# A change to a kernel

A Trainium2 kernel in raw Bass. Each change is traced through the code before it is run; then its result is given, and at the end why.

## The inputs

From the reference program:

~~~python
D_MODEL = 1024
BATCH = 1
SEQ = 256
DEPTH = 1
PLE_DIM = 256
D_FF = 2816
MLA_HEADS = 8
MLA_NOPE = 64
MLA_ROPE = 32
MLA_QK = MLA_NOPE + MLA_ROPE
MLA_V = 64
MLA_Q_RANK = 256
MLA_KV_RANK = 128
ROPE_THETA = 10000.0
DIFF_HEADS = 4
DIFF_QK = 64
DIFF_V = 2 * DIFF_QK
MIX_WIDTH = MLA_HEADS * MLA_V + DIFF_HEADS * DIFF_V
IN_SIZES = (MLA_Q_RANK, MLA_KV_RANK, MLA_ROPE,
            DIFF_HEADS * 2 * DIFF_QK, DIFF_HEADS * 2 * DIFF_QK, DIFF_HEADS * DIFF_V)
N_IN = sum(IN_SIZES)
IN_OFFSETS = [int(v) for v in np.cumsum(IN_SIZES)[:-1]]
Q_BLOCK = 128
EPS = 1e-6
DEPTH_2 = 2
N_EVEN = (DEPTH_2 + 1) // 2
N_ODD = DEPTH_2 // 2
HG_HEADS = 4
HG_DK = 128
HG_DV = 128
HG_WIDTH = HG_HEADS * HG_DK
HG_CHUNK = 32
CV_CH = D_MODEL - HG_HEADS * HG_DV
CV_K = 31
IN_COLS = 4 * HG_WIDTH + 2 * CV_CH
POOL_WINDOWS = (2, 4, 8, 16)
POOL_GROUPS = len(POOL_WINDOWS)
POOL_CH = D_MODEL // POOL_GROUPS
MEM_LEN = 256
XA_HEADS = 4
XA_DH = D_MODEL // XA_HEADS
LN_EPS = 1e-5
RMS_EPS = 1e-6
def setup_inputs(seed=0):
    out = dict(first_inputs(seed))
    for name, value in second_inputs(seed + 1).items():
        if name != "x":
            out[name + "_2"] = value
    return out
def setup_inputs(seed=0):
    import zlib
    import numpy as np
    out = dict(_drawn_inputs(seed))
    spreads = {}
    factors = {'g_ffn1': 5.415,
     'g_mix': 3.133,
     'g_q_lat': 8.0,
     'g_kv_lat': 8.0,
     'g_mla_q': 8.0,
     'g_mla_k': 8.0,
     'g_diff_q': 6.005,
     'g_diff_k': 6.309,
     'g_diff_sub': 5.774,
     'g_ffn2': 7.943,
     'g_ple_in': 8.0,
     'b_ple_gate': 8.0,
     'g_ple_out': 6.263,
     'lb_param_2': 6.795,
     'mem_ln_g_2': 8.0,
     'mem_ln_b_2': 5.492,
     'hg_norm_g_2': 8.0,
     'cv_b_2': 64.0,
     'cv_ln_g_2': 64.0,
     'cv_ln_b_2': 64.0,
     'pool_scale_2': 8.0}
    for name, (base, spread) in spreads.items():
        noise = np.random.default_rng([zlib.crc32(name.encode()), seed]).standard_normal(out[name].shape)
        drawn = base * np.exp(spread * noise) if base else spread * noise
        out[name] = __import__('jax').numpy.asarray(drawn.astype(out[name].dtype))
    for name, factor in factors.items():
        out[name] = (out[name] * factor).astype(out[name].dtype)
    return out
~~~

## The kernel

This version passes the check below. Parts that the changes do not touch are left out, as marked.

~~~python
import math
from contextlib import ExitStack
import numpy as np
import concourse.bass as bass
from concourse import mybir
F32 = mybir.dt.float32
F32R = mybir.dt.float32r
I32 = mybir.dt.int32
ALU = mybir.AluOpType
ACT = mybir.ActivationFunctionType
AX_X = mybir.AxisListType.X
P = 128
S = 256
D = 1024
# ... lines 15 to 20 left out
HG_HEADS, HG_CHUNK = 4, 32
NCHUNK = S // HG_CHUNK
CV_CH, CV_K = 512, 31
CC = CV_CH // P
POOL_WINDOWS = (2, 4, 8, 16)
BAND = P + max(POOL_WINDOWS)
# ... lines 27 to 30 left out
SCALE_MLA = (NOPE + ROPE) ** -0.5
SCALE_DIFF = DIFF_QK ** -0.5
SCALE_XA = (D // XA_HEADS) ** -0.5
# ... lines 34 to 36 left out
BLK = TILES * P
# ... lines 38 to 40 left out
AHEAD = 2
LATER = RAW - 4
WARM = 10
HALF = D // 2
FFN_W = (512,) * 5 + (256,)
FFN_LO = (2,) * 5 + (1,)
FFN_LO_ALL = sum(FFN_LO)
# ... lines 48 to 56 left out
LAT = Q_RANK + KV_RANK + ROPE
# ... lines 58 to 60 left out
QK = NOPE + ROPE
# ... lines 62 to 64 left out
LAYOUT = [("ffn1", FFN_BLOCKS), ("w_in", 12), ("kvup", 1), ("w_dv", 4), ("mem0a", 2), ("qup", 2), ("mem0c", 14),
          ("w_out", 8), ("ffn2", 4), ("ple_proj", 2), ("ffn2b", FFN_BLOCKS - 4), ("mem1a", 2), ("ple_gate", 8), ("ab_in", 20), ("ab_g", 4), ("mem1b", 4), ("ab_out", 8), ("mem1c", 2), ("xa_q0", 8), ("xa_o0", 8),
          ("ffn3", FFN_BLOCKS - AHEAD), ("mem1d", 2), ("pool", 2), ("mem1e", 6),
          ("xa_q1", 8), ("xa_o1", 8), ("ffn4", FFN_BLOCKS - AHEAD)]
FIRST = {}
COUNT = dict(LAYOUT)
NB = 0
# ... lines 72 to 78 stand in the diff
FIRST_CUT = (0, FIRST_W + HALF, FIRST_W + BLK + 2 * S, FIRST_W + BLK + 6 * S)
def first_x(c):
    return 8 + c * S + (0 if c < 2 else BLK)
# ... lines 82 to 87 left out
def slot_before(b):
    c = b - 1
    while c >= 0 and (c in WHOLE or parts_of(c) != parts_of(b) - RING):
# ... lines 91 to 94 left out
for _name, _cols in [("g_ffn1", 8), ("g_mix", 8), ("g_q_lat", 2), ("g_kv_lat", 1), ("g_mla_q", 1), ("g_mla_k", 1),
                     ("g_diff_q", 1), ("g_diff_k", 1), ("lambda", 4), ("g_diff_sub", 1), ("g_ffn2", 8), ("g_ple_in", 8),
                     ("b_ple", 8), ("g_ple_out", 8), ("lb", 12), ("mem_g", 8), ("mem_b", 8), ("hg_g", 4), ("cv_b", 4),
                     ("cv_g", 4), ("cv_lnb", 4), ("rope_q", 2 * ROPE), ("rope_k", 2 * ROPE), ("ln_g", 48), ("ln_b", 48), ("cv_w", CC * CV_K)]:
# ... lines 99 to 136 left out
def build(nc, x_d, first_d, mem_d, pT, prm_d, id_d, cst_d, late_d, row_d, w_d, out):
    with ExitStack() as ctx:
# ... lines 139 to 166 left out
        ARENA = 10368
        arena = sb("arena", [P, ARENA])
# ... lines 169 to 188 left out
        def col(name, k=0, n=1, rows=P):
            return prm[0:rows, PRM[name] + k:PRM[name] + k + n]
# ... lines 191 to 193 left out
        def flat(ap):
            return ap.rearrange("p a b -> p (a b)")
# ... lines 196 to 217 left out
        sq_b, _ = region(s4, 2, 512)
        lat_sqs, _ = region(s4, 2, LAT)
        sq_q, _ = region(ARENA - 8 * 2 * QK, 2, 2, 4 * QK)
        d_out, _ = region(at, 4, S)
        spare = flat(kv_mem[:, 2:4, :])
# ... lines 223 to 236 left out
        ahead_raw, _ = region(at, AHEAD, BLK)
        ahead_hi = [flat(h_hi[:, 4 * k:4 * k + 4, :]) for k in range(AHEAD)]
        ahead_lo = [flat(h_lo[:, 4 * k:4 * k + 4, :]) for k in range(AHEAD)]
        sg, _ = region(0, 2, 512)
        hf, _ = region(2 * 512, 2, 512)
# ... lines 242 to 246 left out
        UB = S + CV_K - 1
        NG = HG_HEADS * NCHUNK
        ub, at = region(0, CC, UB)
        conv, at = region(at, CC, S)
        ag, at = region(at, CC, S)
        s0 = at
        logf, at = region(at, HG_HEADS, S)
        eb, _ = region(s0, HG_HEADS, S)
        sc, _ = region(s0, 2, 512)
# ... lines 256 to 258 left out
        ho_sq_buf, _ = region(s1, 2, HALF)
        s2 = at
        hk, at = region(at, HG_HEADS, S)
        hq, at = region(at, HG_HEADS, S)
        hv, at = region(at, 2, 512)
        s3 = at
# ... lines 265 to 270 stand in the diff
        def state_of(h, n):
            return state[h % 2][:, n // 2, n % 2, :]
        xq = q_mla
        first, _ = region(18 * S, FIRST_CUT[-1])
        first_w = first[:, FIRST_W:FIRST_W + BLK]
        late, _ = region(28 * S, 4 * (BAND + P) + D)
# ... lines 277 to 282 left out
        def sems(names):
            return [sem(n) for n in names.split()]
        x_in = [sem(f"x_in{k}") for k in range(2)]
        first_in = [sem(f"first_in{k}") for k in range(3)]
        mem_in, p_in, prm_in, cst_in, out_done, ones_set = sems("mem_in p_in prm_in cst_in out_done ones_set")
        f_sg, f_h, f_t, f_hh, f_hl = sems("f_sg f_h f_t f_hh f_hl")
        xt_ready, xt_ps, ss_ready, rs_ready, dg_ready, rb_ps, rb_ready = sems(
            "xt_ready xt_ps ss_ready rs_ready dg_ready rb_ps rb_ready")
        raw_in = [sem(f"raw_in{k}") for k in range(RAW)]
        hi_ready, lo_ready, block_done, vec_chain = sems("hi_ready lo_ready block_done vec_chain")
        res_ready, xh_ready, xl_ready, y_ready, na_ready, nd_ready, xn_ready, y_row, over_alpha = sems(
            "res_ready xh_ready xl_ready y_ready na_ready nd_ready xn_ready y_row over_alpha")
        proj_sq, var_ready, lat_norm, lat_t, lat_hi, lat_lo, v_up, vup_evac, dv_evac = sems(
            "proj_sq var_ready lat_norm lat_t lat_hi lat_lo v_up vup_evac dv_evac")
        dq_sum, dq_n, dq_t, diff_evac, dk_n, dk_t = sems(
            "dq_sum dq_n dq_t diff_evac dk_n dk_t")
        f_gu, k_n, kr_n, k_t, k_evac, q_rot, q_t, q_up = sems("f_gu k_n kr_n k_t k_evac q_rot q_t q_up")
        mem_stat, mem_xn, mem_t, mem_g, mem_hi, mem_lo, mem_evac = sems("mem_stat mem_xn mem_t mem_g mem_hi mem_lo mem_evac")
        lam_prod, lam_ps, le_ready, bias_in, lb_ready = sems("lam_prod lam_ps le_ready bias_in lb_ready")
        s_ps, s_biased, s_max, s_exp, s_prob, t_ps, t_copy, o_ps = sems("s_ps s_biased s_max s_exp s_prob t_ps t_copy o_ps")
        mla_hi, mla_lo, do_sq, do_stat, do_rows, do_bc, do_n, do_hi, do_lo = sems(
            "mla_hi mla_lo do_sq do_stat do_rows do_bc do_n do_hi do_lo")
        pin_hi, pin_lo, pp_evac, pp_sqr, pp_sum, pp_stat, pp_var, gate_z, gate_sig = sems(
            "pin_hi pin_lo pp_evac pp_sqr pp_sum pp_stat pp_var gate_z gate_sig")
        ag_sig, u_ready, f_sig, f_ready, k_ready, logf_ready, b_ready, q_evac, v_copy = sems(
            "ag_sig u_ready f_sig f_ready k_ready logf_ready b_ready q_evac v_copy")
        e_ready, hk_ready = sems("e_ready hk_ready")
        sc_ps, sc_ready, kend_ps, kend_tr, ds_ps, st_ready, ho_ps, ho_sq, rooted, hy_t = sems(
            "sc_ps sc_ready kend_ps kend_tr ds_ps st_ready ho_ps ho_sq rooted hy_t")
        g_silu, hy_f, hy_hi, hy_lo = sems("g_silu hy_f hy_hi hy_lo")
        conv_done, conv_ps, conv_stat, conv_na, conv_nd, conv_t, conv_ln, cy_hi, cy_lo = sems(
            "conv_done conv_ps conv_stat conv_na conv_nd conv_t conv_ln cy_hi cy_lo")
        xq_evac, xo_hi, xo_lo, late_in, pool_w, pool_ps, pool_hi, pool_lo, zt_ps = sems(
# ... lines 316 to 321 stand in the diff
        ROOT = {name: k + 1 for k, name in enumerate(ROOTS)}
        FFN3, FFN4 = FIRST["ffn3"] - AHEAD, FIRST["ffn4"] - AHEAD
        AHEAD_AT = {FIRST["xa_q0"] + 4: (0, FIRST["mem1c"]), FIRST["xa_q1"] + 4: (1, FIRST["mem1e"])}
        FILL = {v: n for v, n in ((0, 0), (1, 8), (2, 16), (3, 24), (4, 32), (5, 40), (6, 44), (8, 54), (9, 58))}
# ... lines 326 to 328 left out
        NX = len(XH_PART)
        X_PART = [k for k, (a, b) in enumerate(XH_PART) for _ in range(a, b)]
# ... lines 331 to 334 left out
        Y_LAST = {v: [FIRST[name] + at for at in ats] for v, name, ats in (
            (1, "ffn1", (62, 65)), (2, "w_out", (3, 7)), (3, "ffn2b", (58, 61)))}
        MIX_READ = {c: FIRST["w_out"] + 5 + i for i, pair in enumerate(OUT_K) for c in pair}
        FREE = {1: FIRST["ffn1"] + 60, "mix": FIRST["mem0a"], 3: FIRST["ffn2b"] + 56, 4: FIRST["ab_in"],
                "hy": FIRST["mem1b"], "xo0": FIRST["xa_o0"], "xo1": FIRST["xa_o1"]}
# ... lines 340 to 342 left out
        Z_DONE = {v: (b0 + h0, b0 + last) for v, b0, h0, last in (
            (5, FIRST["ab_out"], 5, 7), (6, FIRST["xa_o0"], 4, 7), (7, FFN3, 62, 65), (9, FIRST["xa_o1"], 4, 7), (10, FFN4, 62, 65))}
# ... lines 345 to 398 left out
        def _(sp):
# ... lines 400 to 405 left out
            for b in range(4, NB):
# ... lines 407 to 430 left out
                if b - LATER == FIRST["ffn3"] + 8:
                    sp.wait_ge(block_done, FIRST["xa_q0"])
# ... lines 433 to 443 left out
        def _(pool):
# ... lines 445 to 468 left out
            nc.gpsimd.memset(ub[:, :, 0:CV_K - 1], 0.0).then_inc(ones_set, 1)
            nc.gpsimd.memset(go_on[:, :, :], 1.0).then_inc(ones_set, 1)
            pool.wait_ge(ones_set, 4)
            nc.gpsimd.memset(flat(go_on).rearrange("p (g s) -> p g s", s=HG_CHUNK)[:, :, 0:1], 0.0).then_inc(ones_set, 1)
# ... lines 473 to 489 left out
        def _(act):
            nb = [0]
            def part_hi(b):
# ... lines 493 to 495 left out
                if FIRST["pool"] <= b < FIRST["pool"] + 2:
                    act.wait_ge(pool_w, b - FIRST["pool"] + 1)
                nc.scalar.activation(w_hi[:, slot(b), :], w_raw[:, b % RAW, :], ACT.Copy).then_inc(hi_ready, 1)
# ... lines 499 to 501 left out
            def blk():
                behind(nb[0])
                nb[0] += 1
                return nb[0] - 1
            def done(b):
                act.wait_ge(block_done, b + 1)
            def x_hi_of(v, lo=0, hi=DC):
                for c in range(lo, hi):
# ... lines 510 to 516 left out
                    nc.scalar.activation(x_hi[:, c, :], turned_x(v, c), ACT.Copy, scale=col(GAIN[v], c)).then_inc(xh_ready, 1)
# ... lines 518 to 523 left out
            def embedding(k):
                done(FIRST["ple_proj"] + k // 2)
                w = slice(2 * k, 2 * k + 2)
                nc.scalar.activation(flat(pp[:, w, :]), PB[PP_BANK[k]][:, :], ACT.Copy).then_inc(pp_evac, 1)
                nc.scalar.activation(flat(pp_sq[:, w, :]), PB[PP_BANK[k]][:, :], ACT.Square).then_inc(pp_sqr, 1)
# ... lines 529 to 535 left out
            def memory_gain(h):
                for c in range(4 * h, 4 * h + 4):
                    act.wait_ge(mem_t, c // 2 + 1)
                    nc.scalar.activation(mem_f[:, c, :], half(2 + c // 2 % 2, c), ACT.Identity, scale=col("mem_g", c),
                                         bias=col("mem_b", c)).then_inc(mem_g, 1)
            def memory_hi():
                for k in range(4):
                    w = slice(2 * k, 2 * k + 2)
                    act.wait_ge(mem_g, 2 * k + 2)
                    nc.scalar.activation(m_hi[:, w, :], mem_f[:, w, :], ACT.Copy).then_inc(mem_hi, 1)
# ... lines 546 to 551 left out
            def token_ffn(f, b0):
                b1 = b0 + (2 if f == 1 else 0)
                def sig(n):
# ... lines 555 to 563 left out
                    for t in range(2):
                        if n == 5 and t:
                            done(b1 + ffn_place("G", n, 3))
                        scale = rs_tok[2 * f][:, t:t + 1] if f < 2 else 1.0
                        nc.scalar.activation(sg[:, t, 0:w], PB[t][:, 0:w], ACT.Silu, scale=scale).then_inc(f_sg, 1)
                def hidden_hi(n):
                    for k in range(FFN_LO[n]):
                        act.wait_ge(f_t, FFN_LO_ALL * f + 2 * n + k + 1)
                        j = 2 * k + (4 if n == 5 else 0)
                        nc.scalar.activation(flat(h_hi[:, j:j + 2, :]), PB[2 + k][:, :], ACT.Copy).then_inc(f_hh, 1)
# ... lines 574 to 628 left out
            def ln_norm(v, t):
                act.wait_ge(rs_ready, 2 * LN[v] + t + 1)
                nc.scalar.activation(x_part(0, t, 1), quarters(PB[Z_BANK[v][0][t]][:, :]), ACT.Identity, scale=ln_r[:, t:t + 1],
                                     bias=ln_m[:, t:t + 1]).then_inc(na_ready, 1)
            def ln_x(v, t, lo=0, hi=DC):
                s = slice(t * P, (t + 1) * P)
                for c in range(lo, hi):
                    act.wait_ge(xt_ps, 12 + 4 * LN[v] + 2 * t + c // 4 + 1)
                    nc.scalar.activation(xs[:, c, 0, s], turned_n(v, c, t), ACT.Identity, scale=col("ln_g", LN_COL[v] + c),
                                         bias=col("ln_b", LN_COL[v] + c)).then_inc(xn_ready, 1)
                    for a, b in XH_PART:
                        if v in (6, 9) and c % 2 and a // 2 == c // 2:
                            act.wait_ge(xn_ready, XN[v] + DC * t + b)
                            nc.scalar.activation(x_hi[:, a:b, s], xs[:, a:b, 0, s], ACT.Copy).then_inc(xh_ready, 1)
            def x_pair(v, k):
                for c in (2 * k, 2 * k + 1):
                    nc.scalar.activation(xs[:, c, 0, :], half(T_BANK[v][k], c), ACT.Identity, scale=col("ln_g", LN_COL[v] + c),
                                         bias=col("ln_b", LN_COL[v] + c)).then_inc(xn_ready, 1)
            def ln_x_all(v, lo, hi):
                for k in range(lo, hi):
# ... lines 649 to 652 left out
                    nc.scalar.activation(x_hi[:, w, :], xs[:, w, 0, :], ACT.Copy).then_inc(xh_ready, 1)
            def mem_blocks(l, lo, hi):
                for m in range(lo, hi):
                    b = nb[0]
                    kind, k, i = fill(l, m)
                    if kind == "k":
                        done(b)
                        nc.scalar.activation(k_mem[l][:, k, :], k_bank(l, k)[:, 0:S], ACT.Copy).then_inc(mem_evac, 1)
                    elif i == 3:
                        done(b)
                        for t in range(2):
                            nc.scalar.activation(v_mem[l][:, t, k * HALF:(k + 1) * HALF], v_bank(l, k)[t][:, :], ACT.Copy, scale=1.0 / ALPHA
                                                 ).then_inc(mem_evac, 1)
                    blk()
            def exponentials(n, head):
# ... lines 668 to 673 left out
                else:
                    scale = SCALE_MLA if head[0] == "mla" else SCALE_XA
                    act.wait_ge(t_ps, n - 1)
                    for t in range(2):
                        ins = nc.scalar.activation(e_buf(n)[:, 0, t, :], half(n % 2, t), ACT.Exp,
                                                   bias=mx[:, t:t + 1], scale=scale, accum_out=sm[:, t:t + 1])
                ins.then_inc(s_exp, 1)
            def turned(n):
                act.wait_ge(t_ps, n + 1)
                nc.scalar.activation(flat(pt_buf(n)), PB[2 + n % 2][:, :], ACT.Copy).then_inc(t_copy, 1)
            def head_out(n, head):
# ... lines 685 to 687 left out
                if kind == "diff":
                    nc.scalar.activation(d_out[:, h, :], o[:, 0:S], ACT.Copy)
                    nc.scalar.activation(xs[:, h, 1, :], o[:, 0:S], ACT.Square).then_inc(do_sq, 1)
                elif kind == "mla":
# ... lines 692 to 694 left out
                    nc.scalar.activation(x_hi[r, h // 2, :], o[r, 0:S], ACT.Copy).then_inc(mla_hi, 1)
                else:
                    if h == 0:
                        act.wait_ge(block_done, FREE[f"xo{l}"])
                    nc.scalar.activation(x_hi[:, 2 * h:2 * h + 2, :], o[:, :].rearrange("p (c s) -> p c s", s=S),
                                         ACT.Copy).then_inc(xo_hi, 1)
            def memory_attention(l):
                n0 = NH + XA_HEADS * l
                steps = {1: "h", 3: "e0", 5: "e1 t0", 6: "e2 t1", 7: "t2 o0 o1 e3 b t3 o2 b b o3 b b"}
                for c in range(DC):
                    blk()
                    for s in steps.get(c, "").split():
# ... lines 707 to 709 left out
                        if s == "h":
                            act.wait_ge(ahead_in, 16 * AHEAD * (l + 1))
                            for k in range(AHEAD):
                                nc.scalar.activation(ahead_hi[k], ahead_raw[:, k, :], ACT.Copy).then_inc(ahead_h, 1)
# ... lines 714 to 718 left out
                            turned(n0 + i)
                        else:
                            head_out(n0 + i, XA[l][i])
# ... lines 722 to 729 stand in the diff
            def first_hi(c):
                nc.scalar.activation(x_hi[:, c, :], first[:, first_x(c):first_x(c) + S], ACT.Copy, scale=first[:, c:c + 1]).then_inc(xh_ready, 1)
            for k in range(2):
# ... lines 733 to 736 left out
                nc.scalar.activation(w_hi[:, 0, w], first_w[:, w], ACT.Copy).then_inc(hi_ready, 1)
# ... lines 738 to 747 left out
            token_ffn(0, FIRST["ffn1"])
# ... lines 749 to 752 left out
            for _ in range(4):
# ... lines 754 to 764 left out
            for k, (a, n) in enumerate(LAT_PARTS):
                for t in range(2):
                    nc.scalar.activation(lat_n[:, t, a:a + n], PB[4 + t][:, a:a + n], ACT.Copy,
                                         scale=lat_r[:, 2 * k + t:2 * k + t + 1]).then_inc(lat_norm, 1)
            blk()
            blk()
            for c, name in ((2, "g_kv_lat"), (0, "g_q_lat"), (1, "g_q_lat")):
                act.wait_ge(lat_t, 1)
                nc.scalar.activation(h_hi[:, c, :], half(4 + c // 2, c), ACT.Copy, scale=col(name, c % 2)).then_inc(lat_hi, 1)
# ... lines 774 to 782 left out
            for t in range(2):
                nc.scalar.activation(v_mla[:, t, :], PB[2 + t][:, :], ACT.Copy).then_inc(vup_evac, 1)
# ... lines 785 to 788 left out
            for j in range(2):
                act.wait_ge(dq_t, j + 1)
                nc.scalar.activation(flat(dq[:, 2 * j:2 * j + 2, :]), PB[6 + j][:, :], ACT.Copy, scale=g_q_scaled).then_inc(diff_evac, 1)
            for _ in range(3):
                blk()
            for j in range(2):
                act.wait_ge(dk_t, j + 1)
                nc.scalar.activation(flat(dk[:, 2 * j:2 * j + 2, :]), PB[j][:, :], ACT.Copy, scale=col("g_diff_k")).then_inc(diff_evac, 1)
            done(blk())
            for t in range(2):
                nc.scalar.activation(dv[:, t, :], PB[2 + t][:, :], ACT.Copy, scale=rs_tok[1][:, t:t + 1]).then_inc(dv_evac, 1)
# ... lines 800 to 806 left out
            def heads_evac(dst, gain, bank, j, turned_in, signal):
                act.wait_ge(turned_in, j + 1)
                nc.scalar.activation(flat(dst[0:QK, 2 * j:2 * j + 2, :]), PB[bank][0:QK, :], ACT.Copy, scale=col(gain, rows=QK)
# ... lines 810 to 818 left out
            for i in range(NH + 2):
# ... lines 820 to 828 left out
                if i == 13:
                    for h in range(DIFF_HEADS):
                        act.wait_ge(do_n, h + 1)
                        nc.scalar.activation(x_hi[:, 4 + h, :], d_out[:, h, :], ACT.Copy).then_inc(do_hi, 1)
# ... lines 833 to 843 left out
            for c in range(2):
                nc.scalar.activation(h_hi[:, 6 + c, :], p_raw[:, c, :], ACT.Copy).then_inc(pin_hi, 1)
            token_ffn(1, FIRST["ffn2"])
# ... lines 847 to 851 left out
            for c in range(DC):
                blk()
                act.wait_ge(gate_z, c + 1)
                nc.scalar.activation(gate[:, c, :], gate[:, c, :], ACT.Sigmoid, bias=col("b_ple", c)).then_inc(gate_sig, 1)
            act.wait_ge(block_done, FREE[4])
# ... lines 857 to 862 stand in the diff
                if n < 8 and n % 2:
                    done(b)
                    nc.scalar.activation(ag[:, n // 2, :], half(4 + n % 4, 0), ACT.Sigmoid).then_inc(ag_sig, 1)
# ... lines 866 to 872 stand in the diff
                    nc.scalar.activation(kt[:, h, :], half(4 + n % 4, 0), ACT.Sigmoid).then_inc(f_sig, 1)
                    nc.scalar.activation(hk[:, h, :], half(4 + n % 4, 0), ACT.Sigmoid, scale=-1.0).then_inc(f_sig, 1)
                    act.wait_ge(lb_ready, 1)
                    act.wait_ge(f_sig, 2 * h + 2)
# ... lines 877 to 885 stand in the diff
                        nc.scalar.activation(hv[:, t, :], PB[4 + t][:, :], ACT.Copy).then_inc(v_copy, 1)
                if n == 14:
                    act.wait_ge(b_ready, 1)
                    nc.scalar.activation(eb[:, :, :], bsum[:, :, :], ACT.Exp).then_inc(e_ready, 1)
# ... lines 890 to 901 stand in the diff
                if h == HG_HEADS - 1:
                    blk()
                    blk()
                    mem_blocks(1, 2, 3)
                act.wait_ge(ho_ps, h + 1)
# ... lines 907 to 912 stand in the diff
            def conv_norm(c):
                act.wait_ge(conv_t, c // 2 + 1)
                nc.scalar.activation(conv[:, c, :], half(4 + c // 2, c), ACT.Silu, scale=col("cv_g", c),
                                     bias=col("cv_lnb", c)).then_inc(conv_ln, 1)
            act.wait_ge(block_done, FREE["hy"])
            for h in range(HG_HEADS):
# ... lines 919 to 922 left out
                nc.scalar.activation(x_hi[:, h, :], half(1 - h % 2, h // 2), ACT.Copy, scale=hg_over[:, h:h + 1]).then_inc(hy_hi, 1)
# ... lines 924 to 927 left out
            nc.scalar.activation(x_part(0, 0, 1), quarters(PB[4][:, :]), ACT.Identity, scale=ln_r[:, 0:1], bias=ln_m[:, 0:1]
                                 ).then_inc(conv_na, 1)
            for pair in ((0, 1), (2, 3)):
# ... lines 931 to 934 left out
                for c in pair:
                    act.wait_ge(conv_ln, c + 1)
                    nc.scalar.activation(x_hi[:, 4 + c, :], conv[:, c, :], ACT.Copy, scale=1.0 / ALPHA).then_inc(cy_hi, 1)
            for n in range(3):
                blk()
            ln_norm(5, 0)
            blk()
            blk()
            ln_norm(5, 1)
# ... lines 944 to 949 left out
            ln_norm(7, 1)
            mem_blocks(1, 8, 9)
            act.wait_ge(over_alpha, 1)
            for c in range(DC):
# ... lines 954 to 956 left out
                nc.scalar.activation(x_hi[:, c, :], pooled(c), ACT.Copy, scale=pool_over[:, c:c + 1]).then_inc(pool_hi, 1)
# ... lines 958 to 962 left out
            ln_norm(8, 0)
            ln_norm(8, 1)
# ... lines 965 to 975 left out
        def _(dve):
            nb = [0]
            chain = [0]
            def link(ins):
                ins.then_inc(vec_chain, 1)
                chain[0] += 1
                dve.wait_ge(vec_chain, chain[0])
            def mark(ins):
                ins.then_inc(vec_chain, 1)
                chain[0] += 1
            def settle():
                dve.wait_ge(vec_chain, chain[0])
# ... lines 988 to 994 left out
            def blk():
                behind(nb[0])
                nb[0] += 1
                return nb[0] - 1
# ... lines 999 to 1011 left out
            def rsqrt_steps(y, v, steps):
                t = rt[0:y.shape[0], 0:y.shape[1]]
                for k in range(steps):
                    link(nc.vector.tensor_tensor(t, y, y, ALU.mult))
                    link(nc.vector.scalar_tensor_tensor(t, t, -0.5, v, ALU.mult, ALU.mult))
                    last = nc.vector.scalar_tensor_tensor(y, t, 1.5, y, ALU.add, ALU.mult)
# ... lines 1018 to 1033 left out
            def token_rstd(v):
                dve.wait_ge(ss_ready, 4 * v + 4)
                link(nc.vector.tensor_tensor(rs_var, sq_sum[v][:, 0:2], sq_sum[v][:, 2:4], ALU.add))
                nc.vector.tensor_scalar(rs_var, rs_var, 1.0 / D, RMS_EPS, ALU.mult, ALU.add).then_inc(var_ready, 1)
# ... lines 1038 to 1045 left out
            def embedding_sum():
# ... lines 1047 to 1049 left out
                nc.vector.tensor_tensor(pp_sq[:, 0, :], pp_sq[:, 0, :], pp_sq[:, 1, :], ALU.add).then_inc(pp_sum, 1)
            def embedding_var():
                dve.wait_ge(pp_stat, 1)
                nc.vector.tensor_scalar(rv[:, 0:S], half(4, 0), 1.0 / D, RMS_EPS, ALU.mult, ALU.add).then_inc(pp_var, 1)
# ... lines 1054 to 1063 left out
            def memory_stats():
# ... lines 1065 to 1072 left out
                nc.vector.tensor_scalar(ln_var.rearrange("p (t o) -> p t o", o=1), ln_var_of, LN_EPS, None, ALU.add).then_inc(var_ready, 1)
# ... lines 1074 to 1089 left out
            def lower_bounds():
# ... lines 1091 to 1095 left out
                nc.vector.tensor_scalar(upper, lower, -1.0, 1.0, ALU.mult, ALU.add).then_inc(lb_ready, 1)
# ... lines 1097 to 1108 left out
            def parameters():
# ... lines 1110 to 1121 left out
                nc.vector.tensor_scalar(pool_over, col("ln_g", LN_COL[7], DC), 1.0 / ALPHA, None, ALU.mult).then_inc(over_alpha, 1)
# ... lines 1123 to 1221 left out
            def last_rows(t):
# ... lines 1223 to 1229 left out
                for w in (w for part, w in Y_PARTS if part == t):
                    dve.wait_ge(vec_chain, chain[0] - 1 + (w.start >= HALF))
                    nc.vector.scalar_tensor_tensor(y_rows[:, t, w], y_mid[:, t, w], ln_r[:, t:t + 1], ln_rows[:, 1, w],
                                                   ALU.mult, ALU.add).then_inc(y_row, 1)
            def residual_rows(f):
# ... lines 1235 to 1241 left out
                for x, (_, b) in parts:
                    nc.vector.tensor_tensor(x, x, b, ALU.add).then_inc(xt_ready, 1)
# ... lines 1244 to 1256 left out
            def ln_stats(v, t):
# ... lines 1258 to 1260 left out
                nc.vector.tensor_scalar(ln_var[:, t:t + 1], ln_mv[t][:, 1:2], eps, None, ALU.add).then_inc(var_ready, 1)
            def ln_norm(v, t):
                dve.wait_ge(rooted, ROOT[v, t])
                r, mean = ln_r[:, t:t + 1], ln_mv[t][:, 0:1]
                nc.vector.tensor_scalar(ln_m[:, t:t + 1], mean, r, -1.0, ALU.mult, ALU.mult).then_inc(rs_ready, 1)
                nc.vector.tensor_scalar(x_part(1, t, 1), quarters(PB[Z_BANK[v][1][t]][:, :]), mean, r, ALU.subtract, ALU.mult
                                        ).then_inc(nd_ready, 1)
            def ln_lo(v, t, lo=0, hi=NX):
                s = slice(t * P, (t + 1) * P)
                for k in range(lo, hi):
                    c = slice(*XH_PART[k])
                    dve.wait_ge(xh_ready, XH[v] + NX * t + k + 1)
                    low(x_lo[:, c, s], xs[:, c, 0, s], x_hi[:, c, s], xl_ready)
# ... lines 1274 to 1281 left out
            def softmax_in(n, head):
                dve.wait_ge(s_ps, n + 1)
                mx = neg_max[n % 2]
                if head[0] == "diff":
# ... lines 1286 to 1288 left out
                    for m in range(2):
                        for t in range(2):
                            k = 2 * m + t
                            nc.vector.tensor_tensor_reduce(e_buf(n)[:, m, t, :], half(m, t), head_bias[head[1]][:, t, :], 1.0, -BIG,
                                                           ALU.add, ALU.max, mx[:, k:k + 1]).then_inc(s_biased, 1)
                    dve.wait_ge(s_biased, 4 * n + 4)
                    nc.vector.tensor_scalar(mx, mx, -1.0, None, ALU.mult).then_inc(s_max, 1)
                else:
                    scale = SCALE_MLA if head[0] == "mla" else SCALE_XA
                    link(nc.vector.tensor_reduce(mx[:, 0:2], PB[n % 2][:, :].rearrange("p (t k) -> p t k", k=S), AX_X, ALU.max))
                    nc.vector.tensor_scalar(mx[:, 0:2], mx[:, 0:2], -scale, None, ALU.mult).then_inc(s_max, 1)
            def softmax_out(n, head):
# ... lines 1301 to 1303 left out
                if head[0] == "diff":
# ... lines 1305 to 1309 left out
                    for t in range(2):
                        ins = nc.vector.scalar_tensor_tensor(e[:, 0, t, :], e[:, 1, t, :], sm[:, 2 + t:3 + t], e[:, 0, t, :],
                                                             ALU.mult, ALU.add)
# ... lines 1313 to 1328 left out
            def memory_attention(l):
                n0 = NH + XA_HEADS * l
                steps = {2: "a b a", 3: "b m0", 4: "p0 b m1", 5: "p1 b", 6: "b m2 p2", 7: "b l0 l1 m3 p3 b l2 b b l3 b b"}
                ahead = 0
                for c in range(DC):
                    done(nb[0])
                    sides = PB[XQ_BANK[l][c]][:, :].rearrange("p (j s) -> p s j", j=2)
                    nc.vector.tensor_reduce(xq[:, c, :], sides, AX_X, ALU.add).then_inc(xq_evac, 1)
                    for s in steps.get(c, "b").split():
# ... lines 1338 to 1340 left out
                        if s == "a":
                            dve.wait_ge(ahead_h, AHEAD * l + ahead + 1)
                            low(ahead_lo[ahead], ahead_raw[:, ahead, :], ahead_hi[ahead], ahead_l)
                            ahead += 1
# ... lines 1345 to 1350 left out
                        else:
                            head_lo(n0 + i, XA[l][i])
                v = 6 + 3 * l
# ... lines 1354 to 1362 stand in the diff
                blk()
                ln_lo(v, 1)
                blk()
# ... lines 1366 to 1379 left out
            token_ffn(0, FIRST["ffn1"])
# ... lines 1381 to 1386 left out
            for _ in range(6):
                blk()
            dve.wait_ge(proj_sq, 6)
            for k, (_, n) in enumerate(LAT_PARTS):
# ... lines 1391 to 1403 left out
            for i, (c, name) in enumerate(((2, "g_kv_lat"), (0, "g_q_lat"), (1, "g_q_lat"))):
                dve.wait_ge(lat_hi, 3 if i else 1)
                low_gain(h_lo[:, c, :], half(4 + c // 2, c), col(name, c % 2), h_hi[:, c, :], lat_lo)
# ... lines 1407 to 1436 left out
            nc.vector.tensor_tensor(kf[:, :, :, NOPE:QK], of_heads(k_cos), of_heads(k_sin), ALU.add).then_inc(kr_n, 1)
# ... lines 1438 to 1471 left out
            nc.vector.tensor_tensor(qr, qr, q_sin, ALU.add).then_inc(q_rot, 1)
            mem_blocks(5, KV_FREE)
            for i in range(NH + 3):
# ... lines 1475 to 1484 left out
                if i == 8:
                    dve.wait_ge(do_stat, 1)
                    link(nc.vector.tensor_scalar(rv[:, 0:S], PB[6][:, 0:S], 1.0 / DIFF_V, RMS_EPS, ALU.mult, ALU.add))
# ... lines 1488 to 1519 left out
            token_ffn(1, FIRST["ffn2"])
# ... lines 1521 to 1527 left out
            def embed(c):
                dve.wait_ge(gate_sig, c + 1)
                link(nc.vector.tensor_tensor(gate[:, c, :], gate[:, c, :], pp[:, c, :], ALU.mult))
                nc.vector.tensor_tensor(xs[:, c, 0, :], turned_x(3, c), gate[:, c, :], ALU.add).then_inc(res_ready, 1)
# ... lines 1532 to 1539 left out
            def embedded_lo(lo, hi):
                for c in range(lo, hi):
                    dve.wait_ge(xh_ready, FILL[4] + c + 1)
                    low(x_lo[:, c, :], xs[:, c, 0, :], x_hi[:, c, :], xl_ready)
# ... lines 1544 to 1553 stand in the diff
                    if k == 0:
                        dve.wait_ge(u_ready, c + 1)
                        ins = nc.vector.tensor_scalar(conv[:, c, :], src, w, col("cv_b", c), ALU.mult, ALU.add)
# ... lines 1557 to 1568 stand in the diff
                for t in range(2):
# ... lines 1570 to 1583 stand in the diff
                if n == 15:
                    dve.wait_ge(e_ready, 2)
                    dve.wait_ge(k_ready, HG_HEADS)
                    nc.vector.tensor_tensor(kt[:, :, :], kt[:, :, :], hk[:, :, :], ALU.mult).then_inc(hk_ready, 1)
# ... lines 1588 to 1590 left out
                if n == 17:
                    dve.wait_ge(hk_ready, 1)
                    dve.wait_ge(e_ready, 3)
                    nc.vector.tensor_tensor(flat(hk).rearrange("p (g s) -> p g s", s=HG_CHUNK),
                                            flat(kt).rearrange("p (g s) -> p g s", s=HG_CHUNK),
                                            decay.rearrange("p (g o) -> p g o", o=1).broadcast_to([P, NG, HG_CHUNK]), ALU.mult
# ... lines 1597 to 1607 stand in the diff
                dve.wait_ge(e_ready, 3)
                dve.wait_ge(ds_ps, (NCHUNK - 1) * (h + 1))
                mark(nc.vector.tensor_copy(state_of(h, 1), PB[0][:, 0:P]))
                for n in range(1, NCHUNK - 1):
                    settle()
                    ins = nc.vector.scalar_tensor_tensor(state_of(h, n + 1), state_of(h, n),
                                                         decay[:, h * NCHUNK + n:h * NCHUNK + n + 1],
                                                         PB[n % 4][:, n // 4 * P:n // 4 * P + P], ALU.mult, ALU.add)
                    if n < NCHUNK - 2:
                        mark(ins)
# ... lines 1618 to 1624 stand in the diff
            conv_taps(5)
            dve.wait_ge(rooted, ROOT["ho"])
            dve.wait_ge(g_silu, 2)
            for h in (0, 2, 1, 3):
                for t in range(2):
                    w, k = slice(h * P, (h + 1) * P), 2 * h + t
                    nc.vector.scalar_tensor_tensor(ho[:, t, w], PB[4 + t][:, w], ho_rc[:, k:k + 1], hg[:, t, w], ALU.mult, ALU.mult
                                                   ).then_inc(hy_f, 1)
            conv_taps(2)
            blk()
            conv_taps(1)
# ... lines 1636 to 1638 left out
            conv_taps(4)
            blk()
            conv_taps(CC * CV_K)
# ... lines 1642 to 1649 left out
            nc.vector.tensor_scalar(ln_var.rearrange("p (t o) -> p t o", o=1), ln_var_of, LN_EPS, None, ALU.add).then_inc(var_ready, 1)
            blk()
            blk()
            dve.wait_ge(rooted, ROOT["conv"])
# ... lines 1654 to 1658 left out
            for c in range(CC):
# ... lines 1660 to 1662 left out
                low_gain(x_lo[:, 4 + c, :], conv[:, c, :], 1.0 / ALPHA, x_hi[:, 4 + c, :], cy_lo)
            while nb[0] < FIRST["ab_out"] + 5:
# ... lines 1665 to 1667 left out
            ln_norm(5, 0)
            ln_stats(5, 1)
            ln_norm(5, 1)
# ... lines 1671 to 1698 left out
        def _(pe):
            nb = [0]
            def blk():
                nb[0] += 1
                return nb[0] - 1
# ... lines 1704 to 2059 left out
            def token_out(v, order, ahead, ready, after, turned=None):
# ... lines 2061 to 2071 left out
                last = [blk() for _ in order[ahead:]]
# ... lines 2073 to 2239 left out
            for c in range(DC):
# ... lines 2241 to 2247 left out
                if c == 1:
# ... lines 2249 to 2251 left out
                    nc.tensor.matmul(half(5, 1), ones, flat(diag), start=True, stop=True).then_inc(rb_ps, 1)
                elif c > 1:
                    chunk(b, half(GATE_BANK[c], 0), x_hi, x_lo)
            for n in range(20):
# ... lines 2256 to 2258 left out
                if 4 <= n < 12 and n % 2 == 0:
                    pe.wait_ge(u_ready, n // 2 - 1)
# ... lines 2261 to 2427 left out
def weight_stream(x):
# ... lines 2429 to 2458 left out
    q, f, v, g, a, ag = np.split(x["ab_w_in_2"][0], 6, axis=1)
# ... lines 2460 to 2467 left out
    ahead = [parts[name][:AHEAD] for name in ("ffn3", "ffn4")]
# ... lines 2469 to 2517 left out
~~~

## The check

Each version is built for the chip and then run in the instruction-level simulator with its race detector on. The run must end, and the outputs must be finite and agree with the reference within bounds. A version can fail by a data race, a semaphore race, a deadlock, NaN or inf, wrong values, a read of memory that it has not written, or a refusal by the build. The simulator fills memory that was never written with NaN and refuses most reads of bytes that still belong to an earlier tile.

## Change 1, to the kernel above

~~~diff
--- before.py
+++ after.py
@@ -72,7 +72,7 @@
 for _name, _count in LAYOUT:
     FIRST[_name] = NB
     NB += _count
-WHOLE = [FIRST["ab_in"] + n for n in (0, 1, *range(10, 16), 20)]
+WHOLE = [FIRST["ab_in"] + n for n in (0, 1, *range(10, 15))]
 def parts_of(b):
     return b + 1 - sum(w <= b for w in WHOLE)
 FIRST_W = 8 + 2 * S
@@ -265,6 +265,10 @@
         kt, at = region(at, HG_HEADS, S)
         kend_t, _ = region(s3, 2, 512)
         hg, at = region(at, 2, HALF)
+        TAP_MADE = 10
+        tap_bufs = [ag, flat(hg).rearrange("p (c s) -> p c s", s=S)]
+        tap_buf = [tap_bufs[i] for i in (0, 1, 0, 1, 0, 1, 0, 1, 0, 0)]
+        tap_last = [max([i for i in range(j) if tap_buf[i] is tap_buf[j]], default=-1) for j in range(TAP_MADE)]
         ho_rc, ho_ss = rstd[:, 0:2 * HG_HEADS], rstd[:, 2 * HG_HEADS:4 * HG_HEADS]
         ho = flat(ag).rearrange("p (t n) -> p t n", n=HALF)
         state = [xs[:, 4 * k:4 * k + 4, 1, :].rearrange("p c (n v) -> p c n v", v=P) for k in range(2)]
@@ -316,6 +320,7 @@
             "xq_evac xo_hi xo_lo late_in pool_w pool_ps pool_hi pool_lo zt_ps")
         ahead_in, ahead_h, ahead_l = sems("ahead_in ahead_h ahead_l")
         row_in, y_set = sems("row_in y_set")
+        tap_made, tap_added = sems("tap_made tap_added")
         LN = {v: k for k, v in enumerate((5, 6, 7, 8, 9, 10))}
         ROOTS = (("rms", 0), "mem", ("rms", 1), "lat", ("rms", 2), ("rms", 3), "ho", "conv",
                  *((v, t) for v in LN for t in range(2)))
@@ -722,8 +727,8 @@
                 v = 6 + 3 * l
                 ln_norm(v, 0)
                 ln_x(v, 0, 0, DC)
+                ln_norm(v, 1)
                 blk()
-                ln_norm(v, 1)
                 blk()
                 ln_x(v, 1, 0, DC)
                 blk()
@@ -857,6 +862,15 @@
             for c in range(DC):
                 act.wait_ge(res_ready, c + 1)
                 nc.scalar.activation(x_hi[:, c, :], xs[:, c, 0, :], ACT.Copy).then_inc(xh_ready, 1)
+            def make_taps(pieces):
+                for j, c in pieces:
+                    act.wait_ge(u_ready, c + 1)
+                    if tap_last[j] >= 0:
+                        act.wait_ge(tap_added, tap_last[j] + 1)
+                    k = CV_K - TAP_MADE + j
+                    nc.scalar.activation(tap_buf[j][:, c, :], ub[:, c, k:k + S], ACT.Copy, scale=col("cv_w", c * CV_K + k)
+                                         ).then_inc(tap_made, 1)
+            TAP_AT = {4: [(0, 0), (0, 1), (1, 0), (1, 1)], 5: [(0, 2), (1, 2)], 7: [(0, 3), (1, 3)], 8: [(2, 0), (2, 1)], 10: [(2, 2)], 11: [(2, 3)], 13: [(3, 0)], 14: [(3, 1), (3, 2), (3, 3), (4, 0)], 16: [(4, 1), (4, 2)], 17: [(4, 3), (5, 0)], 18: [(5, 1), (5, 2), (5, 3), (6, 0)], 19: [(6, 1), (6, 2), (6, 3)]}
             ends = flat(bsum).rearrange("p (g s) -> p g s", s=HG_CHUNK)[:, :, HG_CHUNK - 1:HG_CHUNK]
             for n in range(20):
                 b = FIRST["ab_in"] + n
@@ -866,7 +880,8 @@
                 if n == 12:
                     act.wait_ge(f_ready, HG_HEADS)
                     nc.scalar.activation(logf[:, :, :], logf[:, :, :], ACT.Ln).then_inc(logf_ready, 1)
-                blk()
+                if n != 15:
+                    blk()
                 if 8 <= n < 12:
                     h = n - 8
                     done(b)
@@ -877,9 +892,13 @@
                     nc.scalar.activation(logf[:, h, :], kt[:, h, :], ACT.Identity, scale=upper[:, h:h + 1],
                                          bias=lower[:, h:h + 1]).then_inc(f_ready, 1)
                     nc.scalar.activation(hk[:, h, :], hk[:, h, :], ACT.Copy, scale=upper[:, h:h + 1]).then_inc(k_ready, 1)
+                if n == 14:
+                    make_taps(TAP_AT.get(n, ()))
                 if 12 <= n < 16:
                     done(b)
                     nc.scalar.activation(hq[:, n - 12, :], half(4 + n % 4, 0), ACT.Copy).then_inc(q_evac, 1)
+                if n == 15:
+                    blk()
                 if n == 19:
                     done(b)
                     for t in range(2):
@@ -890,12 +909,16 @@
                     nc.scalar.activation(kt[:, :, :], bsum[:, :, :], ACT.Exp, scale=-1.0).then_inc(e_ready, 1)
                     nc.scalar.activation(decay.rearrange("p (g o) -> p g o", o=1), ends, ACT.Exp
                                          ).then_inc(e_ready, 1)
+                if n != 14:
+                    make_taps(TAP_AT.get(n, ()))
             act.wait_ge(sc_ps, 1)
             for t in range(2):
                 act.wait_ge(kend_ps, t + 1)
                 nc.scalar.activation(kend_t[:, t, :], PB[2 + t][:, :], ACT.Copy).then_inc(kend_tr, 1)
+            make_taps([(7, 0), (7, 1), (7, 2), (7, 3), (8, 0), (8, 1), (8, 2), (8, 3)])
             for h in range(HG_HEADS):
                 if h == HG_HEADS - 2:
+                    act.wait_ge(tap_added, 8)
                     done(FIRST["ab_g"] + 3)
                     for t in range(2):
                         nc.scalar.activation(hg[:, t, :], PB[6 + t][:, :], ACT.Silu).then_inc(g_silu, 1)
@@ -907,6 +930,7 @@
                 for t in range(2):
                     w, k = slice(h * P, (h + 1) * P), 2 * h + t
                     nc.scalar.activation(ho_sq_buf[:, t, w], PB[4 + t][:, w], ACT.Square, accum_out=ho_ss[:, k:k + 1]).then_inc(ho_sq, 1)
+                make_taps(([], [(9, 0), (9, 1), (9, 2), (9, 3)], [], [])[h])
                 if 0 < h < HG_HEADS - 1:
                     blk()
             mem_blocks(1, 3, 5)
@@ -1354,9 +1378,9 @@
                 ln_first(v)
                 ln_stats(v, 0)
                 ln_norm(v, 0)
-                ln_lo(v, 0, 0, 2)
+                ln_lo(v, 0, 0, 3)
                 ln_stats(v, 1)
-                ln_lo(v, 0, 2, 4)
+                ln_lo(v, 0, 3, 4)
                 ln_norm(v, 1)
                 ln_lo(v, 0, 4, NX)
                 blk()
@@ -1544,10 +1568,12 @@
             embed(DC - 1)
             embedded_lo(0, DC)
             taps, made, comes = [0] * CC, [0] * CC, (0, 6, 12, 26)
-            last = [None]
+            last, added = [None], [0]
             def conv_taps(n):
-                for _ in range(min(n, CC * CV_K - sum(taps))):
-                    c = [c for c in range(CC) if taps[c] < CV_K and sum(taps) >= comes[c]]
+                if n:
+                    dve.wait_ge(tap_added, added[0])
+                for _ in range(min(n, CC * (CV_K - TAP_MADE) - sum(taps))):
+                    c = [c for c in range(CC) if taps[c] < CV_K - TAP_MADE and sum(taps) >= comes[c]]
                     c = min(c, key=lambda i: (i == last[0], taps[i]))
                     k, last[0] = taps[c], c
                     src, w = ub[:, c, k:k + S], col("cv_w", c * CV_K + k)
@@ -1557,12 +1583,20 @@
                     else:
                         dve.wait_ge(vec_chain, made[c])
                         ins = nc.vector.scalar_tensor_tensor(conv[:, c, :], src, w, conv[:, c, :], ALU.mult, ALU.add)
-                    if k < CV_K - 1:
+                    if k < CV_K - TAP_MADE - 1:
                         mark(ins)
                         made[c] = chain[0]
                     else:
                         ins.then_inc(conv_done, 1)
                     taps[c] += 1
+            def add_taps(lo, hi):
+                for j in range(lo, hi):
+                    dve.wait_ge(tap_made, CC * (j + 1))
+                    dve.wait_ge(tap_added, added[0])
+                    for c in range(CC):
+                        dve.wait_ge(vec_chain, made[c])
+                    nc.vector.tensor_tensor(flat(conv), flat(conv), flat(tap_buf[j]), ALU.add).then_inc(tap_added, 1)
+                    added[0] = j + 1
             def masked_scores():
                 dve.wait_ge(sc_ps, 1)
                 dve.wait_ge(hk_ready, 4)
@@ -1570,14 +1604,17 @@
                     nc.vector.copy_predicated(sc[:, t, :].rearrange("p (h q) -> p h q", q=P), bc(causal.bitcast(I32), HG_HEADS),
                                               PB[t][:, :].rearrange("p (h q) -> p h q", q=P)).then_inc(sc_ready, 1)
             dve.wait_ge(ones_set, 5)
-            ahead = (0, 0, 2, 1, 3, 0, 0, 0, 0, 0, 0, 27, 8, 0, 1, 11, 0, 0, 4, 4)
-            behind_lo = (0, 0, 3, 0, 3, 0, 14, 0, 0, 0, 0, 0, 0, 0, 0, 0, 0, 0, 0, 3)
+            ahead = (0, 0, 2, 1, 3, 0, 0, 0, 3, 0, 10, 6, 8, 0, 1, 3, 0, 0, 0, 0)
+            behind_lo = (0, 0, 3, 0, 3, 0, 14, 0, 0, 0, 0, 0, 0, 0, 0, 0, 0, 0, 0, 0)
+            add_ahead = {8: (0, 2), 13: (2, 3), 15: (3, 4), 17: (4, 5), 19: (5, 6)}
+            add_behind = {19: (6, 7)}
             for n in range(20):
                 if n < 8 and n % 2:
                     dve.wait_ge(ag_sig, n // 2 + 1)
                     nc.vector.tensor_tensor(ub[:, n // 2, CV_K - 1:], half(3 + n % 4, 0), ag[:, n // 2, :], ALU.mult
                                             ).then_inc(u_ready, 1)
                 conv_taps(ahead[n])
+                add_taps(*add_ahead.get(n, (0, 0)))
                 if n == 12:
                     dve.wait_ge(logf_ready, 1)
                     nc.vector.tensor_tensor_scan(flat(bsum), flat(go_on), flat(logf), 0.0, ALU.mult, ALU.add).then_inc(b_ready, 1)
@@ -1597,11 +1634,15 @@
                                             ).then_inc(hk_ready, 1)
                 if n == 0:
                     blk()
-                if n != 1:
+                if n not in (1, 15):
                     blk()
+                if n == 16:
+                    blk()
+                add_taps(*add_behind.get(n, (0, 0)))
                 conv_taps(behind_lo[n])
             masked_scores()
-            conv_taps(9)
+            add_taps(0, 0)
+            conv_taps(6)
             for h in range(HG_HEADS):
                 if h >= 2:
                     dve.wait_ge(ho_ps, h - 1)
@@ -1618,7 +1659,8 @@
                 ins.then_inc(st_ready, 1)
                 if h >= 2:
                     blk()
-                conv_taps((5, 5, 3, 1)[h])
+                add_taps(*((7, 8), (8, 9), (9, 10), (0, 0))[h])
+                conv_taps((2, 2, 0, 1)[h])
             blk()
             dve.wait_ge(ho_sq, 2 * HG_HEADS)
             nc.vector.tensor_scalar(rv[:, 0:2 * HG_HEADS], ho_ss, 1.0 / P, RMS_EPS, ALU.mult, ALU.add).then_inc(var_ready, 1)
~~~

### Trace

1. The diff, hunk by hunk.
 - `WHOLE` drops entry 15 of `ab_in` and block 0 of `ab_g` (offset 20 from `FIRST["ab_in"]`); it feeds `parts_of` and the weight ring.
 - `TAP_MADE = 10`, `tap_bufs` (`ag`, and `hg` viewed as [P,4,256]), `tap_buf`, `tap_last`.
 - New semaphores `tap_made`, `tap_added`.
 - ACT `memory_attention`: `ln_norm(v, 1)` moves ahead of a `blk()`.
 - ACT `make_taps` and `TAP_AT`; they read `ub` and write `ag`/`hg`.
 - ACT loop over 20: the `blk()` of n = 15 moves later, and taps are placed per n.
 - ACT after the loop: pieces of taps 7 and 8, a wait `tap_added` 8 before the `hg` Silu, tap 9 at h = 1.
 - DVE `memory_attention`: `ln_lo` split 0..3 / 3..4.
 - DVE `conv_taps` stops at 21 taps per channel and waits on `tap_added`; `add_taps` adds whole buffers into `conv`; schedules change, as do the blks at n = 15 and 16.

2. Buffer table. `tap_buf` picks 0,1,0,1,0,1,0,1,0,0. `is` compares list members taken by reference, so `tap_last` = -1,-1,0,1,2,3,4,5,6,8. Tap j uses k = 21 + j, up to 30; `ub[:, c, 30:286]` ends exactly at UB = 286. In bounds.

3. Is `hg` free from n = 4? Its old writer is the Silu, now behind `act.wait_ge(tap_added, 8)`. The last tap in that buffer is j = 7, whose add raises `tap_added` to 8. The first piece waits `u_ready` 1, which DVE raises after its `embed` reads. The region offsets between `logf` and `hk` are left out, so the full overlay cannot be formed. On the printed waits the reuse closes.

4. `ag` against its sigmoid use. The sigmoid for channel c goes to `ag[:, c, :]`, DVE multiplies from it and raises `u_ready` to c+1, and a piece (j, c) waits for `u_ready` c+1. Each row is consumed before being overwritten. Later `ho` lies over `ag`; `conv_taps(5)` comes before the `ho` writes and opens with `dve.wait_ge(tap_added, 10)`, which closes tap 9's read.

5. Does `conv` have all rows before the first whole-buffer add at n = 8? Taps so far: ahead 2+1+3 = 6, behind 3+3+14 = 20, total 26. Then `conv_taps(3)` at n = 8 runs; `comes[3]` is 26, so channel 3 is admitted with 0 taps and gets its k = 0 write first. All four rows are written, and `wait_ge(vec_chain, made[c])` covers each. No NaN from there.

6. Are the counts on `tap_made` a true marker of tap j? Order of increments on ACT:
 - n = 4: (0,0), (0,1), (1,0), (1,1) → counts 1, 2, 3, 4.
 - n = 5: (0,2), (1,2) → 5, 6.
 - n = 7: (0,3), (1,3) → 7, 8.
 - n = 8: (2,0), (2,1) → 9, 10; then (2,2), (2,3) → 11, 12 at n = 10, 11.
 `add_taps` waits `tap_made, CC * (j + 1)`. For j = 0 that is 4, reached by (1,1) at n = 4, though (0,2) is increment 5 and (0,3) is increment 7. The add then reads `flat(tap_buf[0])`, all 1024 columns of `ag`, rows 2 and 3 included.

7. Does another edge cover the two missing rows? DVE runs `add_taps(0, 2)` at n = 8. Before it, at n = 7, it waits `ag_sig` 4. ACT issues that sigmoid at n = 7 after the n = 5 pieces, and ACT is strict FIFO, so (0,2) is plausibly behind that edge. Piece (0,3) is different: it waits `u_ready` 4, which DVE raises after the n = 7 multiply, and it stands after the `ag_sig` 4 sigmoid. `ag_sig` cannot cover it.

8. Could the DVE `blk()` at the end of n = 7 cover it through `hi_ready`? DVE blks by then: two at n = 0, none at n = 1, six for n = 2..7, eight in all. ACT has also done eight, the eighth at the top of n = 7, before `make_taps` at the bottom. With matching block numbers, a conversion in DVE's eighth `blk()` would need only ACT's eighth, which precedes (0,3). The body of `behind` is left out; only a DVE conversion running ahead of ACT's would order it. `conv_taps(3)` waits on `tap_added` 0 and `vec_chain`, both no help.

9. So the write of `ag[:, 3, :]` by piece (0,3) and DVE's read in the j = 0 add have no order between them. The Trainium skill's architecture page says engines run in parallel and synchronise only through semaphores. The wait for j = 1 (`tap_made` 8) comes before the second add, too late for the first. By timing the ACT copy would probably land in time, since DVE has three taps in between, so values may be right; an unordered pair remains.

10. Later taps. j = 2 needs 12 and (2,3) is number 12. j = 3 needs 16: (3,0) at n = 13, three more at n = 14. j = 4 needs 20, and (4,3) at n = 17 is number 20. j = 5 needs 24 at n = 18, j = 6 needs 28 at n = 19. From tap 2 on the order is strict, so these counts hold.

11. Deadlock? (2,0) on ACT n = 8 waits `tap_added` 1, from DVE n = 8, which needs ACT only up to n = 7. (4,0) at n = 14 needs `tap_added` 3 from DVE n = 13. (5,0) at n = 17 needs 4 from DVE n = 15. (6,0) at n = 18 needs 5 from DVE n = 17. (7,0) needs 6 and (8,0) needs 7, both from DVE n = 19. The `hg` wait for 8 is met by DVE at h = 0. (9,0) needs 9, given by DVE h = 1, whose add of tap 8 needs only pieces made before the head loop. No cycle among the printed lines.

12. `conv_done` still fires once per channel at k = 20, out of 84 taps. By the last add, ahead gives 37, behind 20, then 6, 2 and 2: 67 taps, so adds precede the finish; `conv_taps` waits on `tap_added` before touching `conv`. The copy and add operands are SBUF fp32 and legal. The `ln_lo` and `ln_norm` moves keep their own waits.

13. Weighing. The one fault found is certain as a missing edge: DVE's add of tap 0 at n = 8 reads row 3 of `ag` behind a count of 4 that other pieces satisfy, while (0,3) is increment 7. The wait count is monotone with a single incrementing engine, so it reads as a data race rather than a semaphore race. The remaining doubt is the unseen `behind` and the narrowed `WHOLE`. The forecast is that the race detector reports `ag`, written by ACT and read by DVE.

Verdict before the run: it fails with a data race (chance of passing: 12 in 100).

### Result

The version failed with a data race.

~~~text
RaceCondition: Single-core race (core 0)
READ(arena) without proper synchronization with prior op WRITE(arena) which is Activation instruction #465, but this READ is only synchronized with Activation instructions through #464.
Prior Instruction I-2025 : ACT Activation wait:S[u_ready]>=4 out=[dt.float32@arena_set+2936:[[10368, 128], [1, 256]]] in=[dt.float32@arena_set+879:[[10368, 128], [1, 256]], 0, dt.float32@prm_set+442:[[452, 128], [1, 1]], 0] func=ActivationFunctionType.Copy  update:S[tap_made]++1
Current Instruction I-4397 : DVE TensorTensor wait:S[vec_chain]>=192 out=[dt.float32@arena_set+1144:[[10368, 128], [1, 1024]]] in=[dt.float32@arena_set+1144:[[10368, 128], [1, 1024]], dt.float32@arena_set+2168:[[10368, 128], [1, 1024]]] op=AluOpType.add  update:S[tap_added]++1
  F
~~~

## Trying a fix

Steps 6 to 9 found this. I-2025, update `tap_made`, writes arena 2936 = 2168 + 3*256, row 3 of `ag`: piece (0,3), increment 7. I-4397 reads 1024 columns from 2168 behind a count of 4. Tap 0 needs at least 7; 8 covers both interleaved taps.

~~~diff
--- before.py
+++ after.py
@@ -1592,5 +1592,5 @@
             def add_taps(lo, hi):
                 for j in range(lo, hi):
-                    dve.wait_ge(tap_made, CC * (j + 1))
+                    dve.wait_ge(tap_made, CC * max(j + 1, 2))
                     dve.wait_ge(tap_added, added[0])
                     for c in range(CC):
~~~

At count 8 every piece of taps 0 and 1 is written before the first add. Pieces (0,3) and (1,3) are adjacent on ACT and need only `u_ready` 4, raised by DVE before `add_taps(0, 2)`, so no cycle appears. Later counts stay 12, 16 and so on, as issued. The risk is a later fault that this first race hid: the unseen overlap around `hg`, or the moved block calls with the narrower `WHOLE`. Chance of passing: 82 in 100.

The patched version passed the check.

The passing run confirms the fix: at count 8 row 3 of `ag` is written before the first add reads it. This cures the fault and keeps the whole change. For tap 0 the count is one above the needed 7, so its add also waits for (1,3), which the next add waits for anyway. The forecast's worry over `hg`, the moved block calls and `WHOLE` showed no failure; the patched version was not run on a chip.

## Why change 1 failed

The deciding rule comes from the code: a count on one in-order engine proves only the increments up to its value, so a wait must reach the last piece its reader covers, unless another wait orders that piece. Before the change no ACT piece fed `conv`; DVE made all the taps itself, chained through `vec_chain`. A chip is exposed too: the Trainium skill's architecture page says engines run in parallel and synchronise only through semaphores.

The trace in hindsight. Steps 6 and 7 decided it, and both hold: increment 7 against a wait for 4, and `ag_sig` 4 standing before the piece. The message settles the doubt of step 8 over the left-out `behind`: DVE was tied to ACT only through #464, so no hidden edge covered the piece. Step 7's "plausibly" for (0,2) fits that, since (0,2) is issued earlier on ACT. The patched version's pass shows that the narrowed `WHOLE` and the left-out region offsets of step 3 raise no failure in the simulator. Step 9's remark on timing was a guess that no run tested.

To carry over. When one counter signals pieces of several buffers, number the increments in issue order and check that each wait reaches the last piece its reader covers, or that another wait orders the pieces it does not reach, above all when pieces of two buffers interleave.
